# A change to a kernel

A Trainium2 kernel in raw Bass. Each change is traced through the code before it is run; then its result is given, and at the end why.

## The inputs

From the reference program:

~~~python
D_MODEL = 2048
BATCH = 1
SEQ = 256
DEPTH = 1
HEAD_DIM = 64
Q_BLOCK = 128
RMS_EPS = 1e-6
MASK_VALUE = -1e30
ALIBI_MAX_EXP = 8.0
FOX_HEADS = 7
NSA_HEADS = 8
NSA_KV_GROUPS = 2
NSA_CMP_LEN = 32
NSA_CMP_STRIDE = 16
NSA_SEL_BLOCK = 64
NSA_TOP_N = 16
NSA_WINDOW = 512
NSA_FORCE_SCORE = 1e4
DIL_CONFIGS = ((128, 1), (512, 4), (2048, 16))
DIL_HEADS_PER_GROUP = 3
DIL_HEADS = DIL_HEADS_PER_GROUP * len(DIL_CONFIGS)
DIFF_HEADS = 4
DIFF_QK_DIM = 64
DIFF_V_DIM = 2 * DIFF_QK_DIM
MIX_WIDTH = (FOX_HEADS + NSA_HEADS + DIL_HEADS) * HEAD_DIM + DIFF_HEADS * DIFF_V_DIM
D_FF = ((8 * D_MODEL + 3 * 256 - 1) // (3 * 256)) * 256
NSA_KV = NSA_KV_GROUPS * HEAD_DIM
N_IN = sum(w for _, w in IN_SPLITS)
CHUNK = 64
N_MEM = 256
NORM_EPS = 1e-6
NEG_INF = -1e30
A_HEADS = 8
A_HEAD_DIM = 128
A_WIDTH = A_HEADS * A_HEAD_DIM
A_LEFT_CHUNKS = 8
A_BAND = (A_LEFT_CHUNKS + 1) * CHUNK
REL_CLIP = 128
B_HEADS = 16
B_HEAD_DIM = 64
B_WIDTH = B_HEADS * B_HEAD_DIM
DECAY_LORA = 64
def setup_inputs(seed=0):
    out = dict(first_inputs(seed))
    for name, value in second_inputs(seed + 1).items():
        if name != "x":
            out[name + "_2"] = value
    return out
def setup_inputs(seed=0):
    import zlib
    import numpy as np
    out = dict(_drawn_inputs(seed))
    spreads = {}
    factors = {'norm_mix_g': 8.0,
     'norm_ffn_g': 7.757,
     'fox_f_bias': 3.138,
     'nsa_cmp_pos': 6.67,
     'diff_lambda': 3.861,
     'diff_subln_g': 8.0,
     'a_q_g_2': 8.0,
     'a_k_g_2': 8.0,
     'b_mu_w_2': 64.0,
     'b_k_k_2': 64.0,
     'b_k_a_2': 11.862,
     'b_ln_b_2': 22.434,
     'mem_norm_g_2': 8.0,
     'c_q_g_2': 8.0,
     'c_k_g_2': 8.0,
     'a_rel_bias_2': 8.0,
     'b_w2_2': 5.679,
     'b_ln_w_2': 4.788}
    for name, (base, spread) in spreads.items():
        noise = np.random.default_rng([zlib.crc32(name.encode()), seed]).standard_normal(out[name].shape)
        drawn = base * np.exp(spread * noise) if base else spread * noise
        out[name] = jnp.asarray(drawn.astype(out[name].dtype))
    for name, factor in factors.items():
        out[name] = (out[name] * factor).astype(out[name].dtype)
    return out
~~~

## The kernel

This version passes the check below. Parts that the changes do not touch are left out, as marked.

~~~python
import concourse.bass as bass
from concourse import mybir
from contextlib import ExitStack
import numpy as np
P = 128
SEQ = 256
TT = SEQ // P
D = 2048
KT = D // P
DH = 64
FOX, NSA, DIL, DIFF = 7, 8, 9, 4
N_CMP = 15
CMP_LEN, CMP_STRIDE = 32, 16
D_FF = 5632
KF = D_FF // P
CH = 512
LOAD = KT * CH
# ... lines 18 to 21 left out
F32R = mybir.dt.float32r
# ... lines 23 to 29 stand in the diff
    for name, n in (("mem", 4), ("w_in", 12), ("ada_b", N_ADA - N_EARLY), ("w_out", 4), ("ffn", 22), ("down", 12),
                    ("c_q", 2), ("a_qk", 4), ("a_v", 2), ("b_in", 6), ("z_in", 6), ("gates", 12),
                    ("ups", 6), ("w_o", 4)):
        PLAN[name] = (at, n)
# ... lines 34 to 38 left out
    at = 0
# ... lines 40 to 44 left out
N_ALIBI, N_DIL = 8, 9
N_TAB = N_ALIBI + N_DIL + 1
TAB_W = 3 * P
# ... lines 48 to 54 left out
         + [("diff", t, DIFF_Q + t, DIFF_K + t) for t in range(4)])
# ... lines 56 to 63 stand in the diff
N_BLOCK1 = PLAN["c_q"][0]
RING = 4
FILL = PLAN["a_qk"][0]
# ... lines 67 to 74 stand in the diff
          + [(PLAN["w_out"][0] + nb, q) for nb, q in W_OUT_ORDER]
          + [(PLAN[name][0] + i, q) for name, per in (("ffn", 4), ("down", 0))
             for i in range(PLAN[name][1]) for q in range(per or (4, 4, 3)[i % 3])])
# ... lines 78 to 80 left out
LORA = END1 + N_C_Q
UPS_ORDER = (0, 2, 1)
def source_of(g):
    if g < END1:
        return STREAM[g]
    load, q = divmod(g - END1 - (g > LORA), 4)
    load += N_BLOCK1
    i = load - PLAN["ups"][0]
    if 0 <= i < 6:
        load = PLAN["ups"][0] + 2 * UPS_ORDER[i // 2] + i % 2
    return load, q
def unit_of(load, q=0):
    if load >= N_BLOCK1:
        g = END1 + 4 * (load - N_BLOCK1) + q
        return g + (g >= LORA)
    return UNIT_AT[load, q]
# ... lines 97 to 102 left out
FILL_BANKS = (0, 1, 6)
def plan_fill():
# ... lines 105 to 108 left out
    end = unit_of(FILL + N_FILL)
# ... lines 110 to 125 left out
        first, first_low = (at_mm[v, 0], at_mm[v, 8]) if v < end else (len(order) - 1, len(order) - 1)
        for half in range(2):
# ... lines 128 to 130 left out
    for load in range(FILL, FILL + N_FILL):
        last = unit_of(load, 3)
        for m in range(TT):
            i = at_mm[last, 12 * m + 11]
            evict[order[min(i + m, len(order) - 1)]].append((load, m))
# ... lines 136 to 145 stand in the diff
    u, q = HOSTED, 0
    for n in range(N_STEPS):
        left = STEP_MM[n]
# ... lines 149 to 161 left out
        first, first_low = (at_mm[v, 0], at_mm[v, 8]) if v < LAST_HOSTED else (N_STEPS - 1, N_STEPS - 1)
        for half in range(2):
# ... lines 164 to 166 left out
    for k, (i, q, of) in enumerate(HOSTED_UNITS):
        if q == of - 1:
            for m in range(TT):
# ... lines 170 to 182 stand in the diff
        return N_ALIBI + N_DIL if n < FOX else N_ALIBI + n - FOX
# ... lines 184 to 192 left out
def constants():
# ... lines 194 to 201 left out
    tabs = np.zeros((N_TAB, SEQ, SEQ), np.float32)
    for i in range(N_ALIBI):
        tabs[i] = np.where(dist >= 0, -np.float32(2.0 ** (-(i + 1))) * dist, NEG)
# ... lines 205 to 212 left out
    end = np.arange(N_CMP) * CMP_STRIDE + CMP_LEN - 1
# ... lines 214 to 228 left out
    at, r = 0, {}
# ... lines 230 to 255 left out
def hybrid_blocks(nc, A, out):
    ctx = ExitStack()
    with ctx:
# ... lines 259 to 264 left out
        Wb = sb("weights", 2, LOAD)
        xT = sb("xT", KT, SEQ)
        h = sb("h", TT, D)
        xn = sb("xn", TT, D)
        arena = sb("arena", 22000)
        cst = sb("cst", N_CONST)
        misc = sb("misc", 870)
# ... lines 272 to 284 stand in the diff
            return cst[:, a:a + n]
# ... lines 286 to 292 left out
        early = arena[:, 12288:12288 + LOAD].rearrange("p (k n) -> p k n", n=CH)
        qk = arena[:, 0:8192].rearrange("p (t s) -> p t s", s=SEQ)
        tm = arena[:, 8192:12288].rearrange("p (m n) -> p m n", m=TT)
        tabs = arena[:, 12288:12288 + N_TAB * TAB_W].rearrange("p (t w) -> p t w", w=TAB_W)
        at = 12288 + N_TAB * TAB_W
# ... lines 298 to 301 left out
        ada_acc = arena[:, at:at + CH]
# ... lines 303 to 311 left out
        xT_flat = xT[:].rearrange("p k s -> p (k s)")
# ... lines 313 to 323 left out
        h_lo_b = parts("h_low_b", at_byte["xn"] + 4 * 3072, KF - LO_A, SEQ)
        def h_low(k):
            return h_lo_a[:, k:k + 4] if k < LO_A else h_lo_b[:, k - LO_A:k - LO_A + 4]
# ... lines 327 to 335 stand in the diff
        PIECE_AT = {4 + i * 82 // N_LATE: 8 * N_MID + i for i in range(N_LATE)}
        ADA_SUM_AT = {v + 1: N_EARLY + i // 8 for v, i in PIECE_AT.items() if i % 8 == 7}
        ADA_READ_AT = {v + 2: N_EARLY + i // 8 for v, i in PIECE_AT.items() if i % 8 == 7}
# ... lines 339 to 359 left out
        ada_tmp = sb("ada_tmp", CH)
# ... lines 361 to 364 left out
        fd_part = [arena[:, at:at + 1024].rearrange("p (m n) -> p m n", m=TT) for at in (0, 1024, 4096, 5120)]
        S = {n: sem(n) for n in (
# ... lines 367 to 373 stand in the diff
            "lam_in", "lam_exp", "o_ready", "subln_ready", "diff_in", "g_diag", "g_sum", "g_row_ready",
# ... lines 375 to 382 left out
        UNIT_IN = [S[f"unit_in{i}"] for i in range(RING)]
# ... lines 384 to 396 stand in the diff
            return N_CMP if PAIRS[p][0] == "cmp" else P * (qt + 1)
        AH, CHD, BH = 8, 4, 16
        W3 = 1024
        def tokens(at, n=W3):
# ... lines 401 to 466 left out
        ring_lo = parts("unit_low", wb_byte, RING, UNIT)
        unit_hi = parts("unit_high", wb_byte + 4 * RING * UNIT, 2, UNIT)
# ... lines 469 to 475 stand in the diff
        ya_hi, ya_lo = (parts(name, at_byte["arena"] + 4 * at, 4, 1024)
# ... lines 477 to 1364 left out
                V.tensor_tensor(added, added, psum[:, 4:6, 0:P].rearrange("p c (m n) -> p m c n", m=TT), ALU.add).then_inc(s_["qt"], 1)
# ... lines 1366 to 1497 left out
        for name, count in (("mem", 4), ("w_in", N_DENSE), ("w_out", 4), ("ffn", 22), ("down", 4), ("c_q", 2), ("ups", 12),
                            ("w_o", 4)):
# ... lines 1500 to 1502 left out
        def _(sp):
# ... lines 1504 to 1513 left out
            for g in range(N_UNITS):
                if g < RING:
                    sp.wait_ge(s_["mem_done"], 16 - RING + g + 1)
                else:
                    sp.wait_ge(s_["unit_done"], g - RING + 1)
                if g == LORA:
                    src = A["lora_w"].rearrange("p k n -> p (k n)")
                else:
                    load, q = source_of(g)
# ... lines 1523 to 1528 left out
                sp.dma_start(stored[:, :, c], h[:, :, c]).then_inc(s_["out_stored"], 16)
# ... lines 1530 to 1573 stand in the diff
            step = Steps(act, s_["act_step"])
            rounds = [0]
            def copy(out_, in_, scale=1.0):
                return nc.scalar.activation(out_, in_, ACT.Copy, scale=scale)
# ... lines 1578 to 1583 left out
            def read_transposes(n_tiles, scale=None, bias=None, dst=None, factor=1.0):
                dst = xT if dst is None else dst
                for r in range(n_tiles // 2):
                    bank = TRB + rounds[0] % 2
# ... lines 1588 to 1605 left out
            def split_transposes(n_tiles, dst, scale=None, bias=None, first=0):
                for r in range(first // 2, (first + n_tiles) // 2):
                    bank = TRB + rounds[0] % 2
                    rounds[0] += 1
                    act.wait_ge(s_["tr_ready"], rounds[0])
                    src = psum[:, bank].rearrange("p (k s) -> p k s", k=2)
                    if scale is None:
                        ins = copy(dst[:, 2 * r:2 * r + 2], src)
                    elif bias is not None:
                        for j in range(2):
                            k = 2 * r + j
                            ins = nc.scalar.activation(dst[:, k], src[:, j], ACT.Identity,
                                                       bias=bias[:, k:k + 1], scale=scale[:, k:k + 1])
                    else:
                        for j in range(2):
                            k = 2 * r + j
                            ins = copy(dst[:, k], src[:, j], scale=scale[:, k:k + 1])
                    ins.then_inc(s_["z_split"], 1)
# ... lines 1624 to 1647 left out
            nc.scalar.activation(c_act[:], v_("c"), ACT.Tanh, scale=0.5).then_inc(s_["c_exp"], 1)
# ... lines 1649 to 1660 left out
            square_sums(h, 1)
# ... lines 1662 to 1670 stand in the diff
            for q in range(2, 4):
                split_transposes(KT // 4, z_hi, scale_col, mod[:, 0:16], first=q * 4)
                high(q)
            def projected(pos):
                i = W_IN_ORDER[pos]
                act.wait_ge(s_["unit_done"], 4 * pos + 4)
                src = psum[:, 2 * (pos % 2):2 * (pos % 2) + 2]
                if i < 8:
                    copy(qk[:, 4 * i:4 * i + 4], src.rearrange("p b (c s) -> p (b c) s", s=SEQ),
                         scale=DH ** -0.5 if i < 4 else 1.0).then_inc(s_["acc_free"], 1)
                    return
                if i == 8:
                    act.wait_ge(s_["mem_saved"], 16)
                copy(tm[:, :, (i - 8) * CH:(i - 7) * CH], src).then_inc(s_["acc_free"], 1)
# ... lines 1685 to 1726 left out
            def read_probT(n):
# ... lines 1728 to 1733 left out
                copy(probT(n)[0:rows_, :, 0:w],
                     psum[0:rows_, TRB].rearrange("p (j k) -> p j k", j=2)[:, :, 0:w]).then_inc(s_["pt_ready"], 1)
# ... lines 1736 to 1738 left out
            def hosted_high(g, half):
                if half == 0:
                    act.wait_ge(UNIT_IN[g % RING], 16 * (g // RING + 1))
                    act.wait_ge(s_["unit_done"], g - 1)
                c = slice(half * UNIT // 2, (half + 1) * UNIT // 2)
                copy(unit_hi[:, g % 2, c], ring[:, g % RING, c]).then_inc(s_["unit_high" if half else "hosted_half"], 1)
            def hosted_read(i, m, g):
                if m == 0:
                    act.wait_ge(s_["hosted_done"], i + 1)
# ... lines 1748 to 1758 stand in the diff
                copy(z_hi[:, 2 * r:2 * r + 2], psum[:, bank].rearrange("p (k s) -> p k s", k=2)).then_inc(s_["z_split"], 1)
            for n in range(N_STEPS):
# ... lines 1761 to 1771 left out
                    nc.scalar.activation(dil_e[:], dil_e[:], ACT.Exp).then_inc(s_["dil_exp"], 1)
# ... lines 1773 to 1783 stand in the diff
            def read_g_row(n):
                act.wait_ge(s_["g_sum"], n + 1)
                copy(g_row2 if n else g_row, psum[:, 4:8].rearrange("p b n -> p (b n)")).then_inc(s_["g_row_ready"], 1)
# ... lines 1787 to 1796 left out
            act.wait_ge(s_["mod_ready"], 22)
# ... lines 1798 to 1817 left out
        def _(pe):
            rounds = [0]
            def transposes(src, n_tiles, first=0):
                for r in range(first // 2, (first + n_tiles) // 2):
                    bank = TRB + rounds[0] % 2
                    if rounds[0] >= 2:
                        pe.wait_ge(s_["tr_free"], rounds[0] - 1)
                    rounds[0] += 1
                    for j in range(2):
                        for m in range(TT):
                            k = 2 * r + j
                            ins = nc.tensor.transpose(psum[:, bank, (2 * j + m) * P:(2 * j + m + 1) * P],
                                                      src[:, m, k * P:(k + 1) * P], ident)
                    ins.then_inc(s_["tr_ready"], 1)
# ... lines 1832 to 1878 left out
            def ada_sum(i):
                if i < N_EARLY:
                    pe.wait_ge(s_["early_used"], 2 * i + 2)
                    if i:
                        pe.wait_ge(s_["mod_ready"], i + (i > 8))
                else:
                    pe.wait_ge(s_["piece_used"], 8 * (i - N_EARLY + 1))
                    pe.wait_ge(s_["mod_ready"], i + 1 + (i >= N_EARLY + N_MID))
                for j in range(4):
                    ins = nc.tensor.matmul(psum[:, ada_bank(i), j:j + 1],
                                           ada_buf(i)[:, j * P:(j + 1) * P], ones[:, 0:1], start=True, stop=True)
                ins.then_inc(s_["ada_sum"], 1)
# ... lines 1891 to 1893 left out
            pe.wait_ge(s_["tr_free"], rounds[0])
# ... lines 1895 to 1905 left out
            def x_ready(c):
                if c == 0:
                    pe.wait_ge(s_["norm_ready"], 4)
# ... lines 1909 to 1915 stand in the diff
                        transposes(xn, KT // 4)
# ... lines 1917 to 1919 left out
            def cmp_hidden():
                pe.wait_ge(s_["w1_in"], 32)
# ... lines 1922 to 1928 left out
                ins.then_inc(s_["cmp_hidden"], 1)
# ... lines 1930 to 1932 left out
            for pos in range(1, N_DENSE):
                pe.wait_ge(s_["acc_free"], acc + pos + 1)
                for q in range(4):
# ... lines 1936 to 1939 left out
                    slot = 4 * (pos - 1) + q
# ... lines 1941 to 1959 left out
            def scores(n):
# ... lines 1961 to 1965 left out
                else:
                    pe.wait_ge(s_["acc_free"], acc + N_DENSE + 2)
                if p == GROUPS[0][0]:
# ... lines 1969 to 1974 stand in the diff
                    key = kcT[r, :] if kind == "cmp" else qk[r, k, 0:nk]
                    ins = nc.tensor.matmul(psum[:, SB + j, 0:nk], qk[r, q, qs], key, start=True,
                                           stop=not (kind == "fd" and 2 * t + j < FOX))
                for j in range(2):
                    f = 2 * t + j
                    if kind == "fd" and f < FOX:
                        bank = psum[:, SB + j, 0:nk]
# ... lines 1982 to 1999 left out
            def values(n):
# ... lines 2001 to 2005 left out
                pe.wait_ge(s_["pt_ready"], n + 1)
                if p == GROUPS[g][0]:
                    if G >= 2:
                        pe.wait_ge(s_["pv_read"], G - 1)
# ... lines 2010 to 2016 stand in the diff
                    pe.wait_ge(s_["hosted_free"], 4)
# ... lines 2018 to 2029 left out
            def hosted(n):
                for g, a, b in HOSTED_PE[n]:
# ... lines 2032 to 2038 stand in the diff
                        m, part, k = u // 12, u // 4 % 3, u % 4
                        w, x = ((whi, z_hi), (whi, z_lo), (wlo, z_hi))[part]
                        if u == 8:
# ... lines 2042 to 2048 stand in the diff
                            elif j == 2:
# ... lines 2050 to 2063 stand in the diff
                    for m in range(TT):
                        k = 2 * r + j
                        ins = nc.tensor.transpose(psum[:, bank, (2 * j + m) * P:(2 * j + m + 1) * P],
                                                  o[:, m, k * P:(k + 1) * P], ident)
                ins.then_inc(s_["tr_ready"], 1)
            for n in range(N_STEPS):
                hosted(n)
# ... lines 2071 to 2093 stand in the diff
                    of = diag2 if n else diag
                    ins = nc.tensor.matmul(psum[:, 4 + b], ones, of[:, 4 * b:4 * b + 4].rearrange("p k n -> p (k n)"),
                                           start=True, stop=True)
                ins.then_inc(s_["g_sum"], 1)
            def w_out_unit(k, first, last):
                nb, q = W_OUT_ORDER[len(W_OUT_ORDER) - 8 + k]
                unit(LAST_HOSTED + k, 4 * q, 2 * (nb % 2), first, last, z_hi, z_lo)
            pe.wait_ge(s_["scored"], N_ATT)
# ... lines 2102 to 2111 stand in the diff
            g_rows(0)
# ... lines 2113 to 2145 left out
        def _(dve):
# ... lines 2147 to 2166 left out
            def split_transposes(n_tiles, hi, lo, scale=None, first=0):
                for r in range(first // 2, (first + n_tiles) // 2):
                    bank = TRB + z_rounds[0] % 2
                    z_rounds[0] += 1
                    dve.wait_ge(s_["z_split"], z_rounds[0])
                    src = psum[:, bank].rearrange("p (k s) -> p k s", k=2)
                    if scale is None:
                        ins = V.tensor_tensor(lo[:, 2 * r:2 * r + 2], src, hi[:, 2 * r:2 * r + 2].bitcast(F32), ALU.subtract)
                    else:
                        for j in range(2):
                            k = 2 * r + j
                            ins = V.scalar_tensor_tensor(lo[:, k], src[:, j], scale[:, k:k + 1], hi[:, k].bitcast(F32),
                                                         ALU.mult, ALU.subtract)
                    ins.then_inc(s_["tr_free"], 1)
            def split_affine(bias, first):
                for r in range(first // 2, first // 2 + 2):
                    bank = TRB + z_rounds[0] % 2
# ... lines 2184 to 2191 left out
                    V.tensor_tensor(z_lo[:, 2 * r:2 * r + 2], z_full[:, 2 * r:2 * r + 2], z_hi[:, 2 * r:2 * r + 2].bitcast(F32),
                                    ALU.subtract).then_inc(s_["tr_free"], 1)
# ... lines 2194 to 2198 left out
            def ada_part(k0, k1):
                n_early = ada_n[0]
# ... lines 2201 to 2207 stand in the diff
                            dve.wait_ge(s_["ada_sum"], n_early - 1)
                        ins = V.tensor_scalar(acc_, early[:, 0], c_act[:, 0:1], None, ALU.mult)
                    else:
                        if k == KT // 2:
                            dve.wait_ge(s_["early_used"], 2 * n_early + 1)
                        else:
                            dve.wait_ge(s_["ada_step"], ada_steps[0])
                        ins = V.scalar_tensor_tensor(acc_, early[:, k], c_act[:, k:k + 1], acc_, ALU.mult, ALU.add)
                    if (k + 1) % (KT // 2) == 0:
                        ins.then_inc(s_["early_used"], 1)
                    else:
                        ins.then_inc(s_["ada_step"], 1)
# ... lines 2220 to 2231 stand in the diff
                            dve.wait_ge(s_["ada_step"], ada_steps[0])
                        else:
                            dve.wait_ge(s_["piece_used"], i)
                        ins = V.scalar_tensor_tensor(acc_, ada_piece(i)[:, j], c_act[:, k:k + 1], acc_, ALU.mult, ALU.add)
                    if j:
                        ins.then_inc(s_["piece_used"], 1)
                    else:
                        ins.then_inc(s_["ada_step"], 1)
                        ada_steps[0] += 1
            def ada_read(i):
                dve.wait_ge(s_["ada_sum"], i + 1)
                a = VEC["ada_b"][0]
                V.tensor_tensor(mod[:, 4 * i:4 * i + 4], psum[:, ada_bank(i), 0:4], vec[:, a + 4 * i:a + 4 * i + 4],
                                ALU.add).then_inc(s_["mod_ready"], 1)
# ... lines 2246 to 2253 left out
            V.tensor_copy(lam[:, 3:4], lam[:, 0:1]).then_inc(s_["lam_in"], 1)
# ... lines 2255 to 2273 stand in the diff
            dve.wait_ge(s_["lam_exp"], 1)
# ... lines 2275 to 2278 left out
            def fox_logits():
# ... lines 2280 to 2283 left out
                V.scalar_tensor_tensor(fe[:], fz[:], -1.0, fz[:], ALU.mult, ALU.min).then_inc(s_["f_abs"], 1)
            def fox_logs():
                dve.wait_ge(s_["f_ln"], 2)
                step(V.tensor_scalar(fz[:], fz[:], 0.0, None, ALU.min)); step.wait()
                V.tensor_tensor(logf[:], fz[:], fe[:], ALU.subtract).then_inc(s_["logf_ready"], 1)
# ... lines 2289 to 2306 left out
            def gelu_out():
# ... lines 2308 to 2321 stand in the diff
                    slot = 4 * (pos - 1) + q
                    low(4 * pos + q)
                    if slot in ADA_READ_SLOT:
# ... lines 2325 to 2332 stand in the diff
                qt, p = UNIT_ORDER[n]
                kind, t, _, _ = PAIRS[p]
                nk = keys(n)
# ... lines 2336 to 2338 left out
                elif n == 0:
                    dve.wait_ge(s_["tabs_in0"], 16)
                if (qt, p) == (0, GROUPS[2][0]):
                    dve.wait_ge(s_["tabs_in1"], 16)
# ... lines 2343 to 2356 left out
            def items(x, w):
                return x.rearrange("p (i d) -> p i d", d=w)
# ... lines 2359 to 2366 left out
            def finish(G):
# ... lines 2368 to 2371 left out
                if g <= 1:
                    V.tensor_copy(o[:, qt, 512 * g:512 * g + 512], bank_of(G)).then_inc(s_["pv_read"], 1)
                    if g == 0:
# ... lines 2375 to 2384 left out
                        dve.wait_ge(s_["pv_read"], G + 1)
# ... lines 2386 to 2390 left out
                if g <= 4:
                    branch = {2: 1, 3: 2, 4: 0}[g]
                    step(V.tensor_tensor(f, f, gate[:, qt, branch * 8:branch * 8 + 8], ALU.mult)); step.wait()
# ... lines 2394 to 2403 stand in the diff
                ff = f.rearrange("p (h a) -> p h a", a=2)
                step(V.tensor_scalar(ff[:, :, 1], ff[:, :, 1], lam[:, 2:3], None, ALU.mult)); step.wait()
                tmp = ada_tmp.rearrange("p (h a d) -> p h a d", h=2, a=2)
                V.tensor_tensor(items(ada_tmp, 2 * DH), items(bank_of(G), 2 * DH),
                                f.unsqueeze(2).broadcast_to([P, 4, 2 * DH]), ALU.mult).then_inc(s_["pv_read"], 1)
                dve.wait_ge(s_["pv_read"], G + 1)
                c0 = 1536 + (g - 5) * 256
                dst = o[:, qt, c0:c0 + 256].rearrange("p (h d) -> p h d", h=2)
                step(V.tensor_tensor(dst, tmp[:, :, 0], tmp[:, :, 1], ALU.add)); step.wait()
# ... lines 2413 to 2439 left out
            def bank_round(r, bank):
                z_rounds[0] += 1
                dve.wait_ge(s_["z_split"], z_rounds[0])
                V.tensor_tensor(z_lo[:, 2 * r:2 * r + 2], psum[:, bank].rearrange("p (k s) -> p k s", k=2),
                                z_hi[:, 2 * r:2 * r + 2].bitcast(F32), ALU.subtract).then_inc(s_["tr_free"], 1)
            def o_made():
                step.wait()
                V.tensor_copy(small0[:, 0:1], cst[:, 0:1]).then_inc(s_["o_ready"], 1)
            for n in range(N_ATT + 4):
# ... lines 2449 to 2457 left out
                if n - 4 in GROUP_END:
# ... lines 2459 to 2462 left out
                        diff_sums(qt)
# ... lines 2464 to 2472 stand in the diff
                    ada_read(MID_SUM[n])
            dve.wait_ge(s_["mod_ready"], 21)
            V.scalar_tensor_tensor(scale_col[:], mod[:, 64:80], 1.0, v_("norm_ffn"), ALU.add, ALU.mult)\
                .then_inc(s_["mod_ready"], 1)
# ... lines 2477 to 2480 left out
            def residual(name, n, nb):
                acc = FIRST_ACC[name]
                row, tmp = (g_row2, g_tmp2) if n else (g_row, fd_part[nb])
# ... lines 2484 to 2560 left out
    def put(name, w, first=0):
# ... lines 2562 to 2564 left out
    early = ada[:N_EARLY].reshape(N_EARLY, P, 2, LOAD // 2).transpose(0, 2, 1, 3)
# ... lines 2566 to 2573 left out
    for nb in range(4):
# ... lines 2575 to 2578 left out
    const, tabs = constants()
    vec = np.zeros((P, N_VEC), np.float32)
    def vput(name, a):
        at, n = VEC[name]
# ... lines 2583 to 2609 left out
    at = PLAN["ups"][0]
# ... lines 2611 to 2618 left out
    index = np.where(k // 64 <= q // 64, np.clip(q - k, -128, 128) + 128, 257)
# ... lines 2620 to 2639 left out
    A = {k: nc.dram_tensor(f"in_{k}", v.shape, F32, kind="ExternalInput").ap() for k, v in arrays.items()}
# ... lines 2641 to 2644 left out
~~~

## The check

Each version is built for the chip and then run in the instruction-level simulator with its race detector on. The run must end, and the outputs must be finite and agree with the reference within bounds. A version can fail by a data race, a semaphore race, a deadlock, NaN or inf, wrong values, a read of memory that it has not written, or a refusal by the build. The simulator fills memory that was never written with NaN and refuses most reads of bytes that still belong to an earlier tile.

## Change 1, to the kernel above

~~~diff
--- before.py
+++ after.py
@@ -23,7 +23,7 @@
 ALU = mybir.AluOpType
 ACT = mybir.ActivationFunctionType
 AX = mybir.AxisListType.X
-N_ADA, N_EARLY, N_FIRST_ADA, N_MID = 24, 17, 8, 3
+N_ADA, N_EARLY, N_MID = 24, 8, 12
 PLAN = {}
 def plan_loads():
     at = 0
@@ -56,8 +56,8 @@
 NPAIR = len(PAIRS)
 GROUPS = [range(0, 4), range(4, 8), range(8, 12), range(12, 16), range(16, 20), range(20, 22), range(22, 24)]
 GROUP_OF = {p: g for g, r in enumerate(GROUPS) for p in r}
-GROUP_SEQ = ([(qt, g) for qt in range(TT) for g in (1, 0)] + [(0, g) for g in (2, 3, 4, 5, 6)]
-             + [(1, g) for g in (2, 5, 6, 3, 4)])
+GROUP_SEQ = [(0, 1), (0, 0), (1, 1), (1, 0), (0, 4), (0, 2), (0, 3), (1, 2), (1, 3), (0, 5), (0, 6), (1, 5), (1, 6), (1, 4)]
+NSA_FIRST = (4, 2)
 UNIT_ORDER = [(qt, p) for qt, g in GROUP_SEQ for p in GROUPS[g]]
 N_ATT = len(UNIT_ORDER)
 UNIT = LOAD // 4
@@ -67,8 +67,8 @@
 N_FILL, N_PRE, PRE_MM = 30, 160, 12
 F_AV, F_B, F_Z, F_ZB, F_G = 4, 6, 12, 16, 18
 W_IN_USED = 288
-W_IN_ORDER = (7, 8, 0, 1, 2, 3, 4, 5, 6, 9, 10, 11)
-N_DENSE = 10
+W_IN_ORDER = (7, 8, 0, 1, 4, 5, 2, 9, 10, 11, 3, 6)
+N_DENSE = 8
 W_OUT_ORDER = ([(nb, q) for nb in range(4) for q in range(2)]
                + [(1, 3), (0, 3), (0, 2), (1, 2), (2, 2), (2, 3), (3, 2), (3, 3)])
 STREAM = ([(PLAN["w_in"][0] + i, q) for i in W_IN_ORDER for q in range(4)]
@@ -136,10 +136,11 @@
     return parts, ahead, high, low, evict
 FILL_PE, FILL_AHEAD, FILL_HIGH, FILL_LOW, FILL_EVICT = plan_fill()
 HOSTED = 4 * N_DENSE
-HOSTED_UNITS = [(i, q, 4) for i in range(2) for q in range(4)] + [(2 + nb, q, 2) for nb in range(4) for q in range(2)]
+HOSTED_LOADS = W_IN_ORDER[N_DENSE:]
+HOSTED_UNITS = [(i, q, 4) for i in range(4) for q in range(4)] + [(4 + nb, q, 2) for nb in range(4) for q in range(2)]
 LAST_HOSTED = HOSTED + len(HOSTED_UNITS)
-N_STEPS = N_ATT + 3
-STEP_MM = [12] * 8 + [6] * 16 + [7] * 24 + [8] * 3
+N_STEPS = N_ATT + 4
+STEP_MM = [12] * 32 + [9] * 16 + [8] * 3 + [24]
 def plan_hosted():
     parts = [[] for _ in range(N_STEPS)]
     at_mm = {}
@@ -170,13 +171,13 @@
                 evict[min(at_mm[HOSTED + k, 12 * m + 11] + m, N_STEPS - 1)].append((i, m, HOSTED + k))
     return parts, high, low, evict
 HOSTED_PE, HOSTED_HIGH, HOSTED_LOW, HOSTED_EVICT = plan_hosted()
-ADA_COUNT = [(k + 1) * 9 // 2 - k * 9 // 2 for k in range(32)]
-ADA_END = [next(k for k in range(32) if (k + 1) * 9 // 2 >= 16 * (m + 1)) for m in range(N_EARLY - N_FIRST_ADA)]
-ADA_SUM_SLOT = {k + 2: N_FIRST_ADA + m for m, k in enumerate(ADA_END)}
-ADA_READ_SLOT = {k + 4: N_FIRST_ADA + m for m, k in enumerate(ADA_END)}
-MID_PIECE = {(2 * i if i < 12 else 26 + (i - 12) * 18 // 11): i for i in range(8 * N_MID)}
+SLOT_PIECE = [range(k * 65 // 28, (k + 1) * 65 // 28) for k in range(28)]
+MID_PIECE = {**{n: 65 + n for n in range(15)}, **{32 + k: 80 + k for k in range(16)}}
+ADA_END = [next(k for k in range(28) if 8 * m + 7 in SLOT_PIECE[k]) for m in range(8)]
+ADA_SUM_SLOT = {k + 2: N_EARLY + m for m, k in enumerate(ADA_END)}
+ADA_READ_SLOT = {k + 4: N_EARLY + m for m, k in enumerate(ADA_END)}
 MID_SUM = {n + 2: N_EARLY + i // 8 for n, i in MID_PIECE.items() if i % 8 == 7}
-FD_ROUNDS, DIFF_ROUNDS = (20, 21, 22, 23), (48, 49)
+FD_ROUNDS = (28, 29, 30, 31)
 def table_of(kind, t, j):
     if kind == "fd":
         n = 2 * t + j
@@ -272,13 +273,13 @@
         psum = ctx.enter_context(nc.psum_tensor("psum", [P, 8, CH], F32))
         ACC, TRB, OB = 0, 4, 6
         def ada_buf(i):
-            if i % 2 == 0 and i < N_EARLY or N_EARLY <= i < N_EARLY + N_MID:
-                return ada_acc
-            return ada_tmp[:]
+            if i < 16 and i % 2 or i >= N_EARLY + N_MID:
+                return ada_tmp[:]
+            return ada_acc
         def ada_bank(i):
             if N_EARLY <= i < N_EARLY + N_MID:
-                return TRB
-            return OB if i < N_FIRST_ADA or i >= N_EARLY else TRB + 1
+                return TRB + 1 if i < 16 else TRB
+            return OB
         early2 = Wb[:, 1].rearrange("p (k n) -> p k n", n=CH)
         def const(name):
             a, n = CONST[name]
@@ -327,9 +328,12 @@
         xn_flat = xn[:].rearrange("p m n -> p (m n)")
         silu_g, gu = xn_flat[:, 0:1024], xn_flat[:, 1024:2048].rearrange("p (m n) -> p m n", m=TT)
         def ada_piece(i):
-            if i < 12:
-                return xn[:, 0, 1024:2048].rearrange("p (k n) -> p k n", n=CH)
-            at = xT_flat[:, 3072:4096] if i < 8 * N_MID else xn_flat[:, 2048:3072]
+            if i < 80:
+                at = arena[:, 12288 + i % 3 * 1024:12288 + (i % 3 + 1) * 1024]
+            elif i < 8 * N_MID:
+                at = (xT_flat[:, 3072:4096], Wb[:, 1, 3 * UNIT:3 * UNIT + 1024], Wb[:, 1, 3 * UNIT + 1024:4 * UNIT])[i % 3]
+            else:
+                at = xn_flat[:, 2048:3072]
             return at.rearrange("p (k n) -> p k n", n=CH)
         N_PIECES = 8 * (N_ADA - N_EARLY)
         N_LATE = N_PIECES - 8 * N_MID
@@ -367,7 +371,7 @@
             "x_in", "vec_in", "const_in", "mem_unit0", "mem_unit1", "mem_unit2", "mem_unit3", "mem_done", "mem_in1", "acc_free",
             "dve_step", "act_step", "ada_step", "ada_sum", "mod_ready",
             "c_exp", "stat_ready", "root_ready", "norm_ready", "tr_ready", "tr_free",
-            "tabs_in0", "tabs_in1", "w1_in", "early_in0", "early_in1", "early_in2", "early_in3", "early_used", "mem_saved", "piece_in", "piece_used", "gate_exp", "gate_done", "f_abs", "f_ln", "logf_ready",
+            "tabs_in0", "tabs_in1", "w1_in", "ada_in0", "ada_in1", "ada_in2", "ada_in3", "early_used", "mem_saved", "piece_used", "gate_exp", "gate_done", "f_abs", "f_ln", "logf_ready",
             "crow_sum", "crow_ready",
             "blk_ready", "cmp_hidden", "cmp_exp_in", "cmp_exp", "gelu_ready", "cmp_out", "kc_ready",
             "scores", "scored", "exps", "pt_sum", "pt_ready", "pv", "pv_read", "dil_in", "dil_exp",
@@ -384,13 +388,11 @@
         s_ = S
         block = ctx.enter_context(nc.Block())
         def early_of(n):
-            if n >= N_FIRST_ADA:
-                return early, 0, N_FIRST_ADA // 2 + n - N_FIRST_ADA
             return (early2 if n % 2 else early), 2 * (n % 2), n // 2
         small0 = small(2)
         GROUP_END = [UNIT_ORDER.index((qt, GROUPS[g][-1])) for qt, g in GROUP_SEQ]
         DIL_AT = [GROUP_END[GROUP_SEQ.index((qt, 0))] for qt in range(TT)]
-        DIFF_AT = [GROUP_END[GROUP_SEQ.index((qt, 6))] + 6 for qt in range(TT)]
+        DIFF_AT = [GROUP_END[GROUP_SEQ.index((qt, 6))] + 5 for qt in range(TT)]
         SB, OBS1 = 2, (5, 7)
         def keys(n):
             qt, p = UNIT_ORDER[n]
@@ -469,7 +471,7 @@
         z_lo = parts("z_low", wb_byte + 4 * (RING + 2) * UNIT, KT, SEQ)
         prob = arena[:, 19440:20464].rearrange("p (b j k) -> p b j k", b=2, j=2)
         def probT(n):
-            at = xn[:, 1, 1024:2048] if n < 36 else xT_flat[:, 2048:3072]
+            at = xn[:, 1, 1024:2048] if n < 32 else xT_flat[:, 2048:3072]
             return at.rearrange("p (b j k) -> p b j k", b=2, j=2)[:, n % 2]
         z_full = Wb[:, 1].rearrange("p (a k s) -> p a k s", a=2, s=SEQ)[:, 1]
         z_hi = parts("z_high", at_byte["xT"], KT, SEQ)
@@ -1530,44 +1532,37 @@
             sp.wait_ge(s_["out_stored"], 64)
         @block.gpsimd
         def _(pool):
-            def early_half(n, half):
-                k = slice(half * KT // 2, (half + 1) * KT // 2)
-                return pool.dma_start(early[:, k], A["ada_early"][n, half].rearrange("p (k n) -> p k n", n=CH))
             pool.dma_start(mem_x[:, 0], A["mem"][0:P]).then_inc(s_["mem_in"], 16)
-            for n in range(N_FIRST_ADA + 1):
+            for n in range(N_EARLY):
                 buf, which, _ = early_of(n)
                 for half in range(2):
                     if n >= 2:
                         pool.wait_ge(s_["early_used"], 2 * (n - 2) + half + 1)
                     k = slice(half * KT // 2, (half + 1) * KT // 2)
                     pool.dma_start(buf[:, k], A["ada_early"][n, half].rearrange("p (k n) -> p k n", n=CH))\
-                        .then_inc(s_[f"early_in{which + half}"], 16)
-            def early_loads(first, last):
-                with pool.Fori(first, last) as n:
-                    for half in range(2):
-                        pool.wait_ge(s_["early_used"], n * 2 + (half - 1))
-                        early_half(n, half).then_inc(s_[f"early_in{half}"], 16)
+                        .then_inc(s_[f"ada_in{which + half}"], 16)
             pool.wait_ge(s_["acc_free"], FIRST_ACC["mem"] + 4 + 2)
             pool.dma_start(mem_dram, arena[:, 8192:8192 + TT * D]).then_inc(s_["mem_saved"], 16)
             pool.wait_ge(s_["tr_ready"], 16)
             for half in range(2):
                 nc.gpsimd.dma_start(cmp_w1[half * DH:half * DH + DH], A["cmp_w1"]).then_inc(s_["w1_in"], 16)
-            early_loads(N_FIRST_ADA + 1, N_EARLY)
             n_tabs = A["tabs"].shape[1]
+            a = N_ALIBI * TAB_W
             pool.wait_ge(s_["early_used"], 2 * N_EARLY)
-            for half, (a, b) in enumerate(((N_ALIBI * TAB_W, n_tabs), (0, N_ALIBI * TAB_W))):
-                nc.gpsimd.dma_start(arena[:, 12288 + a:12288 + b], A["tabs"][:, a:b]).then_inc(s_[f"tabs_in{half}"], 16)
+            nc.gpsimd.dma_start(arena[:, 12288 + a:12288 + n_tabs], A["tabs"][:, a:n_tabs]).then_inc(s_["tabs_in0"], 16)
             for i in range(N_PIECES):
-                if i:
+                if i == 80:
+                    pool.wait_ge(s_["piece_used"], 80)
+                    nc.gpsimd.dma_start(arena[:, 12288:12288 + a], A["tabs"][:, 0:a]).then_inc(s_["tabs_in1"], 16)
+                    pool.wait_ge(s_["unit_done"], HOSTED + 4 * len(HOSTED_LOADS))
+                elif i >= 8 * N_MID:
                     pool.wait_ge(s_["piece_used"], i)
-                else:
-                    pool.wait_ge(s_["cmp_hidden"], 1)
-                if i == 12:
-                    pool.wait_ge(s_["unit_done"], unit_of(PLAN["w_in"][0] + 11, 3) + 1)
+                elif i >= 3:
+                    pool.wait_ge(s_["piece_used"], i - 2)
                 if i == 8 * N_MID:
                     pool.wait_ge(s_["tr_ready"], R_FFN)
                 src = A["loads"][PLAN["ada_b"][0] + i // 8][:, (i % 8) * 2 * CH:(i % 8 + 1) * 2 * CH]
-                pool.dma_start(ada_piece(i), src.rearrange("p (k n) -> p k n", n=CH)).then_inc(s_["piece_in"], 16)
+                pool.dma_start(ada_piece(i), src.rearrange("p (k n) -> p k n", n=CH)).then_inc(s_[f"ada_in{i % 3}"], 16)
             pool_block2(pool)
         @block.scalar
         def _(act):
@@ -1662,9 +1657,9 @@
             read_mem(1)
             read_mem(2)
             base, acc = PLAN["w_in"][0], FIRST_ACC["w_in"]
-            act.wait_ge(s_["early_used"], 2 * N_FIRST_ADA)
+            act.wait_ge(s_["early_used"], 2 * N_EARLY)
             high(0)
-            act.wait_ge(s_["mod_ready"], N_FIRST_ADA + 1)
+            act.wait_ge(s_["mod_ready"], N_EARLY + 1)
             split_transposes(KT // 2, z_hi, scale_col, mod[:, 0:16])
             high(1)
             read_mem(3)
@@ -1748,11 +1743,15 @@
                 else:
                     act.wait_ge(s_["unit_done"], g + 1)
                 src = psum[:, FILL_BANKS[(2 * i + m) % 3]]
-                if i < 2:
-                    w = W_IN_USED if i else CH
-                    copy(tm[:, m, (2 + i) * CH:(2 + i) * CH + w], src[:, 0:w]).then_inc(s_["hosted_free"], 1)
+                load = HOSTED_LOADS[i] if i < len(HOSTED_LOADS) else None
+                if load is None:
+                    copy(fd_part[i - len(HOSTED_LOADS)][:, m], src).then_inc(s_["hosted_free"], 1)
+                elif load >= 8:
+                    w = W_IN_USED if load == 11 else CH
+                    copy(tm[:, m, (load - 8) * CH:(load - 8) * CH + w], src[:, 0:w]).then_inc(s_["hosted_free"], 1)
                 else:
-                    copy(fd_part[i - 2][:, m], src).then_inc(s_["hosted_free"], 1)
+                    copy(qk[:, 4 * load + 2 * m:4 * load + 2 * m + 2], src.rearrange("p (c s) -> p c s", s=SEQ),
+                         scale=DH ** -0.5 if load < 4 else 1.0).then_inc(s_["hosted_free"], 1)
             def bank_round(r, bank):
                 rounds[0] += 1
                 act.wait_ge(s_["tr_ready"], rounds[0])
@@ -1773,11 +1772,10 @@
                 if n in DIFF_AT:
                     diff_root(DIFF_AT.index(n))
                 if n in FD_ROUNDS:
-                    act.wait_ge(s_["unit_done"], unit_of(PLAN["w_in"][0] + 11, 1) + 1)
-                    bank_round(FD_ROUNDS.index(n), FILL_BANKS[1])
-                if n in DIFF_ROUNDS:
-                    act.wait_ge(s_["unit_done"], unit_of(PLAN["w_in"][0] + 11, 3) + 1)
-                    bank_round(6 + DIFF_ROUNDS.index(n), TRB)
+                    act.wait_ge(s_["unit_done"], unit_of(PLAN["w_in"][0] + HOSTED_LOADS[-1], 1) + 1)
+                    bank_round(FD_ROUNDS.index(n), FILL_BANKS[2])
+                if n == N_ATT + 2:
+                    split_transposes(KT // 4, z_hi, first=12)
             split_transposes(KT // 4, z_hi, first=8)
             high(LAST_HOSTED + 2)
             high(LAST_HOSTED + 3)
@@ -1909,7 +1907,7 @@
                     pe.wait_ge(s_["tr_free"], KT // 2)
             for u in range(16):
                 if u == 15:
-                    ada_sum(N_FIRST_ADA - 1)
+                    ada_sum(N_EARLY - 1)
                 if u >= 14:
                     if u == 14:
                         x_ready(0)
@@ -1969,6 +1967,8 @@
                     pe.wait_ge(s_["crow_ready"], 2)
                 if kind == "cmp":
                     pe.wait_ge(s_["kc_ready"], 2)
+                if (qt, p) == (0, GROUPS[5][0]):
+                    pe.wait_ge(s_["hosted_free"], 8)
                 qs = slice(qt * P, qt * P + P)
                 for j in range(2):
                     r = slice(j * DH, j * DH + DH)
@@ -2010,7 +2010,7 @@
                     elif G == 1:
                         pe.wait_ge(s_["kc_ready"], 2)
                     else:
-                        pe.wait_ge(s_["mod_ready"], N_EARLY + 1)
+                        pe.wait_ge(s_["mod_ready"], 17)
                 if (qt, p) == (0, 3):
                     pe.wait_ge(s_["hosted_free"], 2)
                 if (qt, p) == (0, GROUPS[5][0]):
@@ -2032,7 +2032,8 @@
                     i, q, of = HOSTED_UNITS[g - HOSTED]
                     whi = unit_hi[:, g % 2].rearrange("p (k n) -> p k n", n=CH)
                     wlo = ring_lo[:, g % RING].rearrange("p (k n) -> p k n", n=CH)
-                    width = W_IN_USED if i == 1 else CH
+                    load = HOSTED_LOADS[i] if i < len(HOSTED_LOADS) else None
+                    width = W_IN_USED if load == 11 else CH
                     if a == 0:
                         pe.wait_ge(s_["unit_high"], g + 1)
                     for u in range(a, b):
@@ -2042,7 +2043,7 @@
                             pe.wait_ge(s_["unit_low"], g + 1)
                         j = 2 * i + m
                         if q == 0 and u in (0, 12):
-                            if j == 4:
+                            if j == 2 * len(HOSTED_LOADS):
                                 pe.wait_ge(s_["tr_free"], rounds[0])
                             if j >= 3:
                                 pe.wait_ge(s_["hosted_free"], j - 2)
@@ -2050,14 +2051,22 @@
                                 pe.wait_ge(s_["kc_ready"], 1)
                             else:
                                 pe.wait_ge(s_["acc_free"], acc + N_DENSE + 1)
-                        ins = mm(psum[:, FILL_BANKS[j % 3], 0:width], x[:, 4 * q + k, m * P:(m + 1) * P], w[:, k, 0:width],
-                                 start=(q == 0 and u in (0, 12)), stop=(q == of - 1 and u in (11, 23)), skip_group_check=True)
+                        bank = psum[:, FILL_BANKS[j % 3]]
+                        first, last = q == 0 and u in (0, 12), q == of - 1 and u in (11, 23)
+                        if load is not None and load < 8:
+                            for c in range(2):
+                                cs = slice((2 * m + c) * P, (2 * m + c + 1) * P)
+                                ins = mm(bank[:, c * SEQ:(c + 1) * SEQ], w[:, k, cs], x[:, 4 * q + k],
+                                         start=(first and c == 0), stop=last, skip_group_check=True)
+                        else:
+                            ins = mm(bank[:, 0:width], x[:, 4 * q + k, m * P:(m + 1) * P], w[:, k, 0:width],
+                                     start=first, stop=last, skip_group_check=True)
                         if q == of - 1 and u == 11:
                             ins.then_inc(s_["hosted_done"], 1)
                     if b == PER_UNIT:
                         ins.then_inc(s_["unit_done"], 1)
-            def bank_round(r, bank, ready):
-                pe.wait_ge(s_["o_ready"], ready)
+            def bank_round(r, bank):
+                pe.wait_ge(s_["o_ready"], 1)
                 pe.wait_ge(s_["tr_free"], rounds[0])
                 rounds[0] += 1
                 for j in range(2):
@@ -2071,23 +2080,24 @@
                 if n < N_ATT:
                     scores(n)
                 if 2 <= n < N_ATT + 2:
-                    if n - 1 in DIFF_ROUNDS:
-                        pe.wait_ge(s_["tr_free"], rounds[0])
                     if n - 1 in MID_SUM:
                         pe.wait_ge(s_["mod_ready"], MID_SUM[n - 1] + 2)
                     transpose_probs(n - 2)
-                if n >= 3:
+                if 3 <= n < N_ATT + 3:
                     values(n - 3)
                 if n in FD_ROUNDS:
                     if n == FD_ROUNDS[0]:
-                        pe.wait_ge(s_["hosted_free"], 2)
-                    bank_round(FD_ROUNDS.index(n), FILL_BANKS[1], 1)
-                if n in DIFF_ROUNDS or n in MID_SUM:
+                        pe.wait_ge(s_["hosted_free"], 6)
+                    bank_round(FD_ROUNDS.index(n), FILL_BANKS[2])
+                if n in MID_SUM:
                     pe.wait_ge(s_["pt_ready"], n - 1)
-                if n in DIFF_ROUNDS:
-                    bank_round(6 + DIFF_ROUNDS.index(n), TRB, 2)
-                if n in MID_SUM:
                     ada_sum(MID_SUM[n])
+                if n == N_ATT + 2:
+                    pe.wait_ge(s_["o_ready"], 2)
+                    pe.wait_ge(s_["pt_ready"], N_ATT)
+                    pe.wait_ge(s_["mod_ready"], N_EARLY + N_MID + 1)
+                    pe.wait_ge(s_["pv_read"], len(GROUP_SEQ) - 1)
+                    transposes(o, KT // 4, 12)
             def g_rows(n):
                 pe.wait_ge(s_["g_diag"], n + 1)
                 for b in range(4):
@@ -2102,10 +2112,8 @@
             pe.wait_ge(s_["tr_free"], rounds[0])
             w_out_unit(0, True, False)
             pe.wait_ge(s_["o_ready"], 3)
-            pe.wait_ge(s_["pv_read"], len(GROUP_SEQ))
-            pe.wait_ge(s_["pt_ready"], N_ATT)
             transposes(o, KT // 4, 8)
-            pe.wait_ge(s_["hosted_free"], 2 * 6)
+            pe.wait_ge(s_["hosted_free"], 2 * (len(HOSTED_LOADS) + 4))
             w_out_unit(1, True, False)
             pe.wait_ge(s_["tr_free"], rounds[0])
             w_out_unit(2, False, True)
@@ -2201,7 +2209,7 @@
                 early, which, nth = early_of(n_early)
                 for k in range(k0, k1):
                     if k % (KT // 2) == 0:
-                        dve.wait_ge(s_[f"early_in{which + k // (KT // 2)}"], 16 * (nth + 1))
+                        dve.wait_ge(s_[f"ada_in{which + k // (KT // 2)}"], 16 * (nth + 1))
                     acc_ = ada_buf(n_early)
                     if k == 0:
                         if n_early >= 2:
@@ -2220,12 +2228,13 @@
                         ada_steps[0] += 1
                 ada_n[0] += k1 == KT
             def ada_pieces(i):
-                dve.wait_ge(s_["piece_in"], 16 * (i + 1))
+                n = N_EARLY + i // 8
+                dve.wait_ge(s_[f"ada_in{i % 3}"], 16 * (N_EARLY // 2 + i // 3 + 1))
                 for j in range(2):
                     k = 2 * (i % 8) + j
-                    acc_ = ada_buf(N_EARLY + i // 8)
+                    acc_ = ada_buf(n)
                     if k == 0:
-                        dve.wait_ge(s_["ada_sum"], N_EARLY + i // 8)
+                        dve.wait_ge(s_["ada_sum"], n if n > 16 else n - 1)
                         ins = V.tensor_scalar(acc_, ada_piece(i)[:, 0], c_act[:, 0:1], None, ALU.mult)
                     else:
                         if j:
@@ -2255,19 +2264,19 @@
             V.tensor_scalar(v_("subln"), v_("subln"), 1.0 - LAM_INIT, None, ALU.mult).then_inc(s_["subln_ready"], 1)
             rms(0)
             scale_tokens(mem_x)
-            for i in range(N_FIRST_ADA):
+            for i in range(N_EARLY):
                 ada_part(0, KT)
                 if i:
                     ada_read(i - 1)
                 if i == 4:
                     rms(1)
                     scale_tokens(h)
-            ada_read(N_FIRST_ADA - 1)
-            dve.wait_ge(s_["mod_ready"], N_FIRST_ADA)
+            ada_read(N_EARLY - 1)
+            dve.wait_ge(s_["mod_ready"], N_EARLY)
             V.scalar_tensor_tensor(scale_col[:], mod[:, 16:32], 1.0, v_("norm_mix"), ALU.add, ALU.mult)\
                 .then_inc(s_["mod_ready"], 1)
             dve.wait_ge(s_["mod_ready"], 9)
-            dve.wait_ge(s_["early_used"], 2 * N_FIRST_ADA)
+            dve.wait_ge(s_["early_used"], 2 * N_EARLY)
             for q in range(4):
                 split_affine(mod[:, 0:16], 4 * q)
                 low(q)
@@ -2308,14 +2317,6 @@
                 dve.wait_ge(s_["cmp_exp"], 1)
                 step(V.tensor_scalar(z[4], z[3], 0.5, 0.5, ALU.mult, ALU.add)); step.wait()
                 V.tensor_tensor(z[5], z[4], z[0], ALU.mult).then_inc(s_["gelu_ready"], 1)
-            def ada_run(count):
-                while count:
-                    k = ada_at[0]
-                    end = min(KT, k + count)
-                    ada_part(k, end)
-                    count -= end - k
-                    ada_at[0] = end % KT
-            ada_at = [0]
             beside = {(1, 3): blocks, (2, 3): fox_logits, (3, 1): gelu_in, (3, 3): fox_logs, (4, 0): gelu_out}
             for pos in range(1, N_DENSE):
                 for q in range(4):
@@ -2325,8 +2326,8 @@
                         ada_read(ADA_READ_SLOT[slot])
                     if (pos, q) in beside:
                         beside[pos, q]()
-                    if slot < len(ADA_COUNT):
-                        ada_run(ADA_COUNT[slot])
+                    for i in SLOT_PIECE[slot]:
+                        ada_pieces(i)
             low(HOSTED)
             low(HOSTED + 1)
             def score(n):
@@ -2394,10 +2395,11 @@
                     dst = items(o[:, qt, 1024:1536], DH)
                     if g == 4:
                         step(V.tensor_scalar(f, f, const("valid")[:, qt:qt + 1], None, ALU.mult)); step.wait()
-                    tmp = items(ada_tmp if g > 2 else o[:, qt, 1024:1536], DH)
+                    add = g != NSA_FIRST[qt]
+                    tmp = items(ada_tmp if add else o[:, qt, 1024:1536], DH)
                     V.tensor_tensor(tmp, items(bank_of(G), DH), f.unsqueeze(2).broadcast_to([P, 8, DH]), ALU.mult)\
                         .then_inc(s_["pv_read"], 1)
-                    if g > 2:
+                    if add:
                         dve.wait_ge(s_["pv_read"], G + 1)
                         step(V.tensor_tensor(dst, dst, tmp, ALU.add)); step.wait()
                     return
@@ -2464,9 +2466,9 @@
                     if qt == 1 and g in (0, 4):
                         o_made()
                 if n in FD_ROUNDS:
-                    bank_round(FD_ROUNDS.index(n), FILL_BANKS[1])
-                if n in DIFF_ROUNDS:
-                    bank_round(6 + DIFF_ROUNDS.index(n), TRB)
+                    bank_round(FD_ROUNDS.index(n), FILL_BANKS[2])
+                if n == N_ATT + 2:
+                    split_transposes(KT // 4, z_hi, z_lo, first=12)
                 if n in MID_PIECE:
                     ada_pieces(MID_PIECE[n])
                 if n in MID_SUM:
~~~

### Trace

1. Hunks in order.
- Constants: `N_EARLY` 17→8, `N_MID` 3→12, `N_FIRST_ADA` removed.
- `GROUP_SEQ` reordered, `NSA_FIRST` added. `W_IN_ORDER` reordered, `N_DENSE` 10→8, `HOSTED_LOADS` of four loads (3, 6 among them), `N_STEPS` = N_ATT+4, `STEP_MM` new.
- `SLOT_PIECE`, `MID_PIECE`, `ADA_*`, `FD_ROUNDS` (28..31); `DIFF_ROUNDS` removed.
- `ada_buf`, `ada_bank`, `ada_piece` remapped; semaphores `ada_in0..3` replace `early_in*` and `piece_in`.
- `DIFF_AT` +5; `probT` switches buffer at 32.
- Pool: loads and tabs resequenced. Act: `hosted_read` into `qk`. PE: hosted matmuls, waits. DVE: pieces in dense slots, `NSA_FIRST`.

2. Plan counts. UNIT_ORDER has 2·24 = 48 units, N_ATT = 48, N_STEPS = 52. STEP_MM has 32+16+3+1 = 52 entries, sum 384+144+24+24 = 576. HOSTED_UNITS is 16+8 = 24 units of 24 plan entries = 576. The counts agree. HOSTED = 32, LAST_HOSTED = 56.

3. Order of loads. W_IN_ORDER = (7,8,0,1,4,5,2,9,10,11,3,6). Positions 0..7 are dense: 7,8,0,1,4,5,2,9. HOSTED_LOADS = (10,11,3,6). Are q/k tiles of the first groups dense? Load i writes qk tiles 4i..4i+3, so tiles 12..15 (load 3) and 24..27 (load 6) come late. The diff q tiles sit in these, judging by the added wait `(qt, p) == (0, GROUPS[5][0])` for `hosted_free` ≥ 8. Groups 0 to 4 would use loads 0, 1, 2, 4, 5, 7; the PAIRS lines are left out except diff.

4. Does `hosted_free` ≥ 8 arrive without deadlock? Group lengths in sequence are 4,4,4,4,4,4,4,4,4,2,2,2,2,4. The group (0,5) starts at unit 36. Four hosted loads are 16 units × 24 = 384 plan entries, and 32 steps × 12 = 384, so they finish at step 31. Eviction for m=1 lands at step min(31+1, 51) = 32. Scores at n = 36 waits for 8, which Act signals at step 32. Closed.

5. GROUP_END: G=0..8 end at 3,7,11,15,19,23,27,31,35; (0,5) 37, (0,6) 39, (1,5) 41, (1,6) 43, (1,4) 47. DIFF_AT = 39+5 = 44 and 43+5 = 48. finish runs at n−4 in GROUP_END: (0,6) at 43, (1,6) at 47. The loop runs to n = 51, finishing (1,4) at 51. The line `if qt == 1 and g in (0, 4)` calls `o_made()`: at g=0 (G=3, n=19) and g=4 (n=51). A third `o_ready` value, 3, is waited on before `transposes(o, KT//4, 8)`.
The added PE wait `o_ready` ≥ 2 at n = 50 precedes `transposes(o, KT // 4, 12)`, the diff columns.

6. Who supplies the second increment? If only g=4 and diff: the increment in the second diff normalization at n = 50 gives 2 and g=4 at 51 gives 3. The removed code used ready 2 for diff rounds too, and ready 3 for columns 8..11. The diff increment is in omitted lines. The ordering diff then g=4 matches. Before, (1,4) was also last. Closed.

7. Transposes at n = 50: rounds 6 and 7. DVE `split_transposes(..., first=12)` at n = 50, Act at n = 50. `bank = TRB + rounds[0] % 2`. The three engines keep separate counters (`rounds`, `z_rounds`); z_rounds parity must match PE's. The dense code used `z_rounds` already with TRB + z_rounds%2, and DVE's FD rounds use an explicit bank while incrementing all three. FD_ROUNDS are four rounds and 4 is even, then this is two. Bank parity between engines is unchanged from before (six versus four plus two). PE waits `pt_ready` ≥ N_ATT, so TRB is released by probability reads; PE `pv_read` ≥ 13 frees OBS1 bank 5.

8. Is `pv_read` ≥ 13 right? GROUP_SEQ has 14 entries. At n = 50 PE has issued values(47), G = 13. Value 13 means G=0..12 read. Bank 5 or 7: `OBS1 = (5, 7)` alternates, so bank_of(G) for G = 13 might be index G%2 = 1, bank 7, and G = 12 bank 5. TRB is 4 and 5, so waiting for 12's read clears 5. DVE reads G=12 (end 43) at n = 47. No cycle. The `mod_ready` ≥ 21 wait covers bank 4.

9. mod_ready tally. ada_reads 0..7 give 8, the scale gives 9, then ada index i gives i+2. MID sums: mid index N_EARLY+N_MID−1 = 19, its read gives 21. PE waits N_EARLY+N_MID+1 = 21; DVE later waits 21. In `ada_sum`, i ≥ 8 waits `i + 1 + (i >= 20)`. For i=8: 9, met. For i=20: 22, met by 21 reads plus the norm_ffn scale. Closed.

10. Pieces. SLOT_PIECE: k·65//28, over 28 slots = 65 pieces, 0..64. Slots are pos 1..7 × 4 = 28. MID_PIECE maps n 0..14 to 65..79, then 32..47 to 80..95. 96 = 8·12. MID_SUM: i = 71 (n=6), 79 (n=14), 87 (n=39), 95 (n=47) give sums at n = 8: 16; 16: 17; 41: 18; 49: 19. ADA_END m=0..7 covers pieces to 63; last index 63 in slot: 27 spans 62..64, so slot 27. ADA_SUM_SLOT then has key 29 for m=7, and ADA_READ_SLOT key 31, beyond the 28 slots. Are these executed?

11. m=6: piece 55. k=23: 53..54; k=24: 55..57. Sum slot 26, read slot 28. m=5: piece 47: k=20 spans 46..47, sum 22, read 24. So read 14 has slot 28 and sum/read 15 have 29, 31. The PE loop `for pos in range(1, N_DENSE)` gives slots 0..27, its hosting lines partly omitted (1941-1959). The DVE loop printed runs `ada_read(ADA_READ_SLOT[slot])` only for slot ≤ 27. MID_SUM holds 16..19 only. Nothing printed reads 14 or 15 in `for n` steps.

12. Recount of slot arithmetic. 28·65/28 = 65; 27·65 = 1755, //28 = 62; 62..64 contains 63. 24·65 = 1560, //28 = 55; 25·65 = 1625//28 = 58. Confirmed: reads at 28 and 31, sum at 29. In the preceding constants: ADA_COUNT covered 32 slots out of 36 dense ones (pos 1..9), leaving 4 slots of drain: end 31, sum 33, read 35. The change has 28 slots with no drain.
Is the drain elsewhere? 1941-1959 on PE (in the dense loop body) and 2333-region on DVE. The DVE lines between `low(HOSTED+1)` and `def score(n)` are printed with no ada_read. But score and the MID_PIECE handling at the end of the DVE loop are printed: `if n in MID_SUM: ada_read(MID_SUM[n])`.

13. MID_SUM again: `{n + 2: N_EARLY + i // 8 for n, i in MID_PIECE.items() if i % 8 == 7}`. i=71: 8+8 = 16; 79: 17. Sums 14, 15 absent.

14. What is the range of the slot variable? `slot = 4 * (pos - 1) + q` on both engines, max 4·6+3 = 27.15. The consequence, by count. DVE reads 0..7 plus scale give 9; slot reads for i = 8..13 give 15. Read 14 (key 28) and read 15 (key 31) are not reached by the dense loop. PE at step 8 issues `ada_sum(MID_SUM[8])` = `ada_sum(16)`, which waits `mod_ready` ≥ 17. DVE at n = 7 runs piece 72 (n=17), waiting `ada_sum` ≥ 17; PE's sum 15 (key 29) is not met either. PE waits for 17 while DVE can offer 15. `values` for G=2 also waits for 17.
Piece 64 at slot 27 waits only for `ada_sum` ≥ 15, supplied by sum 14 at slot 26, so the run gets into the attention steps first.
Lines 2449-2457 of the DVE loop and 1941-1959 of PE are left out; the printed lines show no drain.

16. Piece buffers. Three 1024-word slots at 12288, semaphore `ada_in{i%3}`. Previous counts: 8 early loads give which 0..3 four each, so 16·4 = 64; piece i waits 16·(4+i//3+1). i=0 gives 80. Correct. The pool starts after `early_used` ≥ 16, when all early loads are consumed, and tabs at 12288+8·384 = 15360 = 12288+3072 begin exactly where the pieces end. Reuse for i ≥ 3 waits `piece_used` ≥ i−2, i.e. piece i−3 consumed. For i = 81, 82 the buffers are disjoint and `unit_done` ≥ 48 frees the Wb unit 3 slice. These close.

17. `NSA_FIRST` = (4, 2): qt 0 starts with g=4 and qt 1 with g=2, matching GROUP_SEQ; the first overwrites `o`, the rest add. Closed.

18. Weighing: the buffers, load counts and group order close. The standing fault is that `ADA_READ_SLOT` keys 28 and 31 and `ADA_SUM_SLOT` key 29 exceed the last dense slot 27, so on the printed lines `mod_ready` stays at 15 while PE waits for 17. That would stop on every schedule, unless an omitted line drains them. The forecast is a hang.

Verdict before the run: it deadlocks (chance of passing: 32 in 100).

### Result

The version deadlocked.

~~~text
DeadlockException: Deadlock detected!
simulate(): machine quiescent with 37 timeline(s) still parked — deadlock:
  core 0 I-1012: parked on SemWait { wait: SyncWait { sync_type: semaphore, id: 130, ant_name: Some("piece_used"), wait_mode: sem_ge_imm, wait_value: Some(70), wait_reg: None }, receive_overhead_ns: 8 }
  core 0 I-1458: parked on SemWait { wait: SyncWait { sync_type: semaphore, id: 148, ant_name: Some("pt_sum"), wait_mode: sem_ge_imm, wait_value: Some(3), wait_reg: None }, receive_overhead_ns: 4 }
  core 0 I-170: parked on SemWait { wait: SyncWait { sync_type: semaphore, id: 205, ant_name: Some("unit_done"), wait_mode: sem_ge_imm, wait_value: Some(35), wait_reg: None }, receive_overhead_ns: 0 }
  core 0 I-18737: parked on SemWait { wait: SyncWait { sync_type: semaphore, id: 145, ant_name: Some("scores"), wait_mode: sem_ge_imm, wait_value: Some(5), wait_reg: None }, receive_overhead_ns: 11 }
  core 0 I-5545: parked on SemWait { wait: SyncWait { sync_type: semaphore, id: 114, ant_name: Some("mod_ready"), wait_mode: sem_ge_imm, wait_value: Some(17), wait_reg: None }, receive_overhead_ns: 29 }
[cut]
~~~

## Trying a fix

Steps 10 to 12 and 14 found it: `ADA_READ_SLOT` keys 28 and 31 and `ADA_SUM_SLOT` key 29 lie past slot 27, so `mod_ready` stops at 15 below the parked 17. With `scores` parked at 5, the first blocked wait is likely `values(0)` in step 3.

~~~diff
--- before.py
+++ after.py
@@ -172,5 +172,5 @@
     return parts, high, low, evict
 HOSTED_PE, HOSTED_HIGH, HOSTED_LOW, HOSTED_EVICT = plan_hosted()
-SLOT_PIECE = [range(k * 65 // 28, (k + 1) * 65 // 28) for k in range(28)]
+SLOT_PIECE = [range(min(65, k * 65 // 24), min(65, (k + 1) * 65 // 24)) for k in range(28)]
 MID_PIECE = {**{n: 65 + n for n in range(15)}, **{32 + k: 80 + k for k in range(16)}}
 ADA_END = [next(k for k in range(28) if 8 * m + 7 in SLOT_PIECE[k]) for m in range(8)]
~~~

All 65 pieces now end in slot 23. The eight ends are 2, 5, 8, 11, 14, 17, 20, 23, so the last sum falls in slot 25 and its read in slot 27, giving `mod_ready` 17. The main risk was hidden until now: piece 72 at step 7 waits for `ada_sum(16)`, which PE issues in step 8, and piece 88 at step 40 waits for step 41. The parked counts suggest that this lead is tolerable, but left-out hosted scheduling may disagree. Chance of passing: 66 in 100.

The patched version passed the check.

The pass confirms that moving the last sum and read into slots 25 and 27 ends the deadlock, and that the lead of pieces 72 and 88 is tolerated. The parked counts could not show the latter, since PE had stopped at step 3, before either piece. The patched version was not run on a chip. The patch cures the fault: the missing sum and reads are now issued. It gives up the even spread over 28 slots, since slots 24 to 27 carry no pieces. Issuing the late sum and reads after the dense loops would be another place for them. Placing the first blocked wait in `values(0)` rested partly on left-out lines.

## Why change 1 failed

The rule comes from the code: an entry keyed by slot runs only if the loop reaches its key, and `slot = 4 * (pos - 1) + q` ends with `N_DENSE`. Before the change the loop had 36 slots, and the last read stood at 35.

A chip would hang too (not run): the increments are absent from the program, and the Trainium skill's page on debugging hangs lists unsatisfiable semaphore waits as a cause.

The trace in hindsight. The forecast was right, and by the real cause, which steps 10 to 12 found.

Step 14 is false in where PE stops. "PE at step 8 issues `ada_sum(MID_SUM[8])`" is never reached, and "`values` for G=2 also waits for 17" names the wrong group: the final `else` is G = 0, so PE parks at step 3 in `values(0)`. DVE likewise stops waiting for `scores` 5, before piece 72 at n = 7. The total of 15 is right.

Step 9 closed the `mod_ready` tally too early: it takes every read as performed, while reads 14 and 15 are not. Its "21 reads plus the norm_ffn scale" is also miscounted: 22 is the 20 reads 0 to 19 plus two scale increments.

Step 6 rested on left-out lines for the second `o_ready` increment, and step 8 guessed the bank of G = 13. The deadlock settles the doubt about an omitted drain: there is none ahead of the parked wait.

To carry over. When a change shortens a loop that triggers work from a table keyed by slot, or rebuilds that table, compute every key with its added delay against the last slot, and count the semaphore that those entries feed against its first later wait.
